# A change to a kernel

A Trainium2 kernel in Tile for eight cores. Each change is traced through the code before it is run; then its result is given, and at the end why.

## The inputs

From the reference program:

~~~python
D_MODEL = 1024
BATCH = 1
SEQ = 512
DEPTH = 2
CHUNK = 64
Q_BLOCK = 128
DIFF_HEADS = 4
DIFF_QK_DIM = 64
DIFF_V_DIM = 2 * DIFF_QK_DIM
DIFF_QK_WIDTH = DIFF_HEADS * 2 * DIFF_QK_DIM
DIFF_WIDTH = DIFF_HEADS * DIFF_V_DIM
SSM_WIDTH = D_MODEL - DIFF_WIDTH
SSM_GROUP = 16
SSM_GROUPS = SSM_WIDTH // SSM_GROUP
SSM_STATE = 64
EVEN_IN = 2 * DIFF_QK_WIDTH + DIFF_WIDTH + SSM_WIDTH
FOX_HEAD_DIM = 64
FOX_HEADS = D_MODEL // FOX_HEAD_DIM
FOX_IN = 3 * D_MODEL + FOX_HEADS
D_FF = 4 * D_MODEL
ROPE_THETA = 10000.0
LN_EPS = 1e-5
RMS_EPS = 1e-6
DEEPNORM_ALPHA = (2 * DEPTH) ** 0.25
DEEPNORM_BETA = (8 * DEPTH) ** -0.25
N_EVEN = (DEPTH + 1) // 2
N_ODD = DEPTH // 2
kernel_name = "hybrid_diffattn_s5_fox_deepnorm"
~~~

The reference program's inputs, by name, type and shape, before any split over the cores:

~~~text
x: bfloat16 [1, 512, 1024]
ab_w_in: bfloat16 [1, 1024, 2048]
ab_lambda: bfloat16 [1, 4, 64]
ab_subln_g: bfloat16 [1, 4, 128]
ssm_a_re: bfloat16 [1, 32, 64]
ssm_a_im: bfloat16 [1, 32, 64]
ssm_log_dt: bfloat16 [1, 32]
ssm_b_re: bfloat16 [1, 32, 64, 16]
ssm_b_im: bfloat16 [1, 32, 64, 16]
ssm_c_re: bfloat16 [1, 32, 16, 64]
ssm_c_im: bfloat16 [1, 32, 16, 64]
ssm_d: bfloat16 [1, 512]
ssm_glu_w: bfloat16 [1, 512, 512]
ssm_glu_b: bfloat16 [1, 512]
ab_w_out: bfloat16 [1, 1024, 1024]
fox_w_in: bfloat16 [1, 1024, 3088]
fox_b_f: bfloat16 [1, 16]
fox_w_out: bfloat16 [1, 1024, 1024]
ln1_g: bfloat16 [2, 1024]
ln1_b: bfloat16 [2, 1024]
ffn_w1: bfloat16 [2, 1024, 4096]
ffn_w2: bfloat16 [2, 4096, 1024]
ln2_g: bfloat16 [2, 1024]
ln2_b: bfloat16 [2, 1024]
~~~

## The kernel

This version passes the check below. Parts that the changes do not touch are left out, as marked.

~~~python
import math
from contextlib import ExitStack
import ml_dtypes
import numpy as np
import concourse.bass as bass
from concourse import mybir
BF = mybir.dt.bfloat16
F32 = mybir.dt.float32
A = mybir.AluOpType
AF = mybir.ActivationFunctionType
AX = mybir.AxisListType
G8 = [list(range(8))]
C8 = ("core_a", "core_b", "hbm")
C4 = ("core_a", "core_b")
ALPHA = 4.0 ** 0.25
LAM_INIT = 0.8 - 0.6 * math.exp(-0.3 * 0)
NEG = -1.0e30
MAGIC = 12582912.0
TWO_PI = 6.2831850
LNSET = "natural_log_exp_and_others"
TRIG = "trig_and_small"
NAMES = "abcdefghijklmnopqrstuvwxyzABCDEFGHIJKLMNOPQRSTUVWXYZ"
ORDER = ""
A_HI = float(np.float32(ALPHA).astype(ml_dtypes.bfloat16))
A_LO = ALPHA - A_HI
# ... lines 26 to 42 left out
def _constants():
    ident = np.eye(128, dtype=np.float32)
    rm = np.zeros((128, 128), np.float32)
# ... lines 46 to 50 left out
    ang = np.arange(512, dtype=np.float32)[:, None] * inv[None, :]
    idx = np.arange(128) % 32
    cosk = np.cos(ang).astype(np.float32).T[idx]
    sink = np.sin(ang).astype(np.float32).T[idx]
    q, k = np.arange(128)[:, None], np.arange(128)[None, :]
    fm = np.where(k <= q, 0.0, NEG).astype(np.float32)
    ca = np.concatenate([ident, rm, fm], axis=1)
    cb = np.concatenate([cosk, sink], axis=1)
    par = []
    for hf in range(2):
        toks = np.concatenate([np.arange(64) + 64 * (2 * j + hf) for j in range(4)])
        ms = np.zeros((128, 256), np.float32)
        for jl in range(2):
            lim = (2 * jl + hf + 1) * 64
# ... lines 65 to 68 left out
    pm = np.zeros((2, 128, 4), np.float32)
# ... lines 70 to 74 left out
        pm[hf, 1, 3] = -1.0
        pm[hf, 65, 3] = -1.0
    return _bf(ca), _bf(cb), _bf(pb), pm, np.tile(jv[None], (128, 1)).astype(np.float32)
class _Weave:
    def __init__(self, filler):
# ... lines 80 to 82 left out
        self.chains = []
    def add(self, gen, at=0.0):
        self.chains.append([at, gen, None])
    def run(self):
# ... lines 87 to 130 left out
def kernel(tc, ins, outs):
    nc = tc.nc
    PE, ACT, V, P, SP = nc.tensor, nc.scalar, nc.vector, nc.gpsimd, nc.sync
    out = outs[0]
    with ExitStack() as es:
# ... lines 136 to 139 left out
        def T(shape, dt=BF, name=None, **kw):
            n[0] += 1
            return sb.tile(shape, dt, name=name or f"t{n[0]}", **kw)
        def K(shape, dt=BF, name=None, **kw):
            return sb.tile(shape, dt, name=name, **kw)
        def PS(dt=F32, w=512):
            n[0] += 1
            return ps.tile([128, w if dt == F32 else 2 * w], dt, name=f"ps{n[0]}", tag="b")
        def mm(o, l, r, start, stop):
            return PE.matmul(o, lhsT=l, rhs=r, start=start, stop=stop, skip_group_check=True)
        def dep(a, b, sync=True):
            cls = mybir.DependencyClass.Sync if sync else mybir.DependencyClass.NoSync
            tc.add_manual_dep(a.ins, b.ins.name, mybir.DependencyInfo(cls, mybir.DependencyReason.DATA), reason="order")
# ... lines 153 to 158 left out
        pid = SP.partition_id()
# ... lines 160 to 162 left out
        E_ = mybir.EngineType
# ... lines 164 to 169 left out
        m1 = T([128, 8, 128], name="m1")
        S = T([128, 2, 2, 129], name="S")
        prm = K([72, 128], name="prm")
        wff = K([128, 8, 128], name="wff")
        are = T([128, 2], name="are")
        aim = T([128, 2], name="aim")
        ldt = T([128, 2], name="ldt")
        ca_ = K([128, can.shape[1]], name="ca_")
        ACT.dma_start(out=aim[:], in_=ins["ssm_a_im"][0].rearrange("(b g) p -> (g p) b", b=2), allow_slow_non_contiguous=True)
        ACT.dma_start(out=are[:], in_=ins["ssm_a_re"][0].rearrange("(b g) p -> (g p) b", b=2), allow_slow_non_contiguous=True)
        ACT.dma_start(out=ca_[:], in_=ca_d[:])
# ... lines 181 to 197 left out
        SP.dma_start(out=wu, in_=win[:, :, bass.ds(pid * 64 + 1536, 64)])
        bsb = T([128, 2, 2, 16], name="bsb")
        SP.dma_start(out=bsb[:, 0], in_=ins["ssm_b_re"][0].rearrange("(b g) p h -> (g p) b h", b=2))
        SP.dma_start(out=bsb[:, 1], in_=ins["ssm_b_im"][0].rearrange("(b g) p h -> (g p) b h", b=2))
        csb = T([64, 2, 2, 64], name="csb")
        SP.dma_start(out=wk, in_=win[:, :, bass.ds(hd * 128 + 512, 128)])
        for ri, nm in enumerate(("ssm_c_re", "ssm_c_im")):
            SP.dma_start(out=csb[:, ri, 0], in_=ins[nm][0].rearrange("g h p -> (g h) p"))
        SP.dma_start(out=wq, in_=win[:, :, bass.ds(hd * 128, 128)])
        SP.dma_start(out=wv, in_=win[:, :, bass.ds(hd * 128 + 1024, 128)])
        pm = K([128, 4], F32, name="pm")
        cb = T([128, cbn.shape[1]], name="cb")
        pb = T([128, pbn.shape[2]], name="pb")
        pidp = P.partition_id()
        P.memset(big3[:, 3584:4096], 0.0)
        P.memset(S[:, :, :, 0:1], 0.0)
        P.memset(wff[:], 0.0)
        P.memset(prm[64:72, :], 0.0)
        P.dma_start(out=cb[:], in_=cb_d[:])
        P.dma_start(out=pb[:], in_=pb_d[bass.ds(pidp % 2, 1)].rearrange("o p c -> (o p) c"))
        P.dma_start(out=pm[:], in_=pm_d[bass.ds(pidp % 2, 1)].rearrange("o p c -> (o p) c"))
        lamv = T([128, 4, 64], name="lamv")
        SP.dma_start(out=lamv[:], in_=ins["ab_lambda"][0].rearrange("a b -> (a b)").unsqueeze(0).to_broadcast([128, 256]).rearrange("p (a b) -> p a b", a=4))
        SP.dma_start(out=prm[69:70, 0:64], in_=ins["ssm_d"][:, :])
        SP.dma_start(out=prm[68:69, :], in_=ins["ab_subln_g"][0])
        SP.dma_start(out=prm[64:68, :], in_=ins["ssm_glu_b"][0].rearrange("(c p) -> c p", p=128))
        for i, nm in enumerate(("ln1_g", "ln1_b", "ln2_g", "ln2_b")):
            SP.dma_start(out=prm[16 * i : 16 * i + 16, :], in_=ins[nm].rearrange("l (c p) -> (l c) p", p=128))
        bfb = K([128, 2], name="bfb")
        bfc = K([128, 1], F32, name="bfc")
        gluw = K([128, 4, 512], name="gluw")
        SP.dma_start(out=gluw[:], in_=ins["ssm_glu_w"][0].rearrange("(k p) c -> p k c", p=128))
        SP.dma_start(out=bfb[:], in_=ins["fox_b_f"][:, :].to_broadcast([128, 2]))
        wout = [K([128, 8, 1024], name="wout0"), None]
        w1 = [K([128, 8, 512], name="w1_0"), None]
        w2 = [K([128, 4, 1024], name="w2_0"), None]
        wfq = K([128, 8, 128], name="wfq")
        wfk = K([128, 8, 128], name="wfk")
        wfv = K([128, 8, 128], name="wfv")
        wf2 = K([128, 8, 2], name="wf2")
        wo0 = ins["ab_w_out"][0].rearrange("(k p) c -> p k c", p=128)
        w1v = [ins["ffn_w1"][l].rearrange("(k p) c -> p k c", p=128) for l in range(2)]
# ... lines 240 to 242 left out
        fin = ins["fox_w_in"][0].rearrange("(k p) c -> p k c", p=128)
        wo1 = ins["fox_w_out"][0].rearrange("(k p) c -> p k c", p=128)
        def later_loads():
            for q4 in range(4):
                yield SP.dma_start(out=w1[0][:, 2 * q4 : 2 * q4 + 2], in_=w1v[0][:, 2 * q4 : 2 * q4 + 2])
            for q4 in range(4):
                yield SP.dma_start(out=w2[0][:, q4], in_=w2v[0][:, q4])
            yield SP.dma_start(out=wf2[:], in_=fin[:, :, bass.ds(pid * 2 + 3072, 2)], allow_slow_non_contiguous=True)
            for w_, off in ((wfk, 1024), (wfq, 0), (wfv, 2048)):
                for hh in range(2):
                    yield SP.dma_start(out=w_[:, 4 * hh : 4 * hh + 4], in_=fin[:, 4 * hh : 4 * hh + 4, bass.ds(pid * 128 + off, 128)])
            for k in range(8):
                yield SP.dma_start(out=wout[1][:, k], in_=wo1[:, k])
            for q4 in range(4):
                yield SP.dma_start(out=w1[1][:, 2 * q4 : 2 * q4 + 2], in_=w1v[1][:, 2 * q4 : 2 * q4 + 2])
            for q4 in range(4):
                yield SP.dma_start(out=w2[1][:, q4], in_=w2v[1][:, q4])
        loads = later_loads()
        def pace(i_, n_=1):
            for _ in range(n_):
                d_ = next(loads, None)
                if d_ is not None:
                    dep(d_, i_)
        for _ in range(3):
            next(loads)
        ident, rmat, fmS = ca_[:, 0:128], ca_[:, 128:256], ca_[:, 256:384]
        cosk, sink = cb[:, 0:512], cb[:, 512:1024]
        cosq, sinq = pb[:, 0:256], pb[:, 256:512]
        mS = pb[:, 512:768]
# ... lines 272 to 276 left out
        one1 = K([128, 1], F32, name="one1")
# ... lines 278 to 281 left out
        V.memset(epsr[:], 1e-6)
        ones_d = K([128, 128], name="ones_d")
        V.memset(ones_d[:], 1.0 / 1024.0)
        ones_v = T([128, 128], name="ones_v")
        V.memset(ones_v[:], 1.0 / 128.0)
        qaug = K([128, 2, 512], name="qaug")
        kaug = K([128, 2, 512], name="kaug")
        H2 = range(2)
        a2a0 = [K([128, 8, 2, 32], name=f"a2a0_{X}") for X in H2]
        agd = [[K([128, 8, 8, 32], name=f"agd{i}_{X}") for X in H2] for i in range(3)]
        rsd = [[[K([128, 8, 4, 32], name=f"rsd{l}_{X}_{j}") for j in H2] for X in H2] for l in H2]
# ... lines 293 to 296 left out
        sems = list(cc.sems)
        def xchg(dst, src, **kw):
            s = sems.pop(0)
            inc = cc.remote_dma_broadcast_einops(dst, src, remote_sem=s, **kw)
            return cc.wait_inc(s, inc, acquire=[dst])
        GATHER = dict(repeat="R p f -> S p R f")
        A2A = dict(rearrange="R p S f -> S p R f")
        dump = pw.tile([128, 512], F32, name="dump")
        def filler(n_):
            for _ in range(n_):
                mm(dump[:], warm[:, 0:128], warm[:], True, True)
        def rt(o):
            return o.rearrange("p (r t) -> p r t", r=8)
        es.enter_context(tc.manual_schedule(engines={E_.PE, E_.Activation, E_.DVE, E_.Pool}))
# ... lines 311 to 318 left out
        ca = T([128, 2, 2, 5, 16], name="ca")
# ... lines 320 to 332 left out
        def c_setup():
            yield ("V", 2.0, 2.0)
            V.memset(big3[:, 0:3584], 0.0)
            yield ("wait", "vb")
            yield ("G", 0.9, 0.9)
            P.memset(qaug[64:128, 0, :], 0.0)
            P.memset(qaug[0:64, 1, :], 0.0)
            yield ("G", 0.9, 0.9)
            P.memset(qaug[64:66, 0, :], -8.0)
            P.memset(qaug[0:2, 1, :], -8.0)
            yield ("set", "setup")
            yield ("wait", "x3")
            for X in H2:
                yield ("G", 0.4, 0.4)
                P.tensor_copy(hres[X][:], xT[:, :, bass.ds(pidp * 32 + 256 * X, 32)])
            yield ("G", 1.0, 1.0)
            P.tensor_scalar(aih[:], ident, A_HI, None, op0=A.mult)
            P.tensor_scalar(ail[:], ident, A_LO, None, op0=A.mult)
            yield ("G", 1.0, 1.0)
            P.tensor_copy(bfc[0:64], bfb[0:64, 1:2])
            P.tensor_copy(bfc[64:128], bfb[64:128, 0:1])
            yield ("set", "hres")
        def c_par():
            yield ("at", 3.6)
            yield ("A", 0.15, 0.3)
            i0 = ACT.activation(dtc[:], ldt[:], AF.Exp)
            lm = T([128, 2], F32, name="lm")
            tk = T([128, 2], F32, name="tk")
# ... lines 361 to 389 left out
        vb = []
        def wrap(eng, w_, js, nm):
            vv = T([128, 2, w_], F32, name="vv" + nm, tag="xz" if nm == "b" else "vv5")
            vk = T([128, 2, w_], F32, name="vk" + nm, tag="xza" if nm == "b" else "vk5")
# ... lines 394 to 396 left out
            return vv, vk
        def c_parb():
            yield ("wait", "nu")
            yield ("at", 5.4)
            yield ("G", 2.3, 2.4)
            vb.extend(wrap(P, 128, jv[:, 5:133], "b"))
            yield ("set", "vb")
        def c_lam():
            lsc = T([128, 2], F32, name="lsc")
            lpr = T([128, 2, 64], F32, name="lpr")
            lamq = lamv[:].rearrange("p (a b) d -> p a b d", b=2)
            yield ("at", 14.0)
            yield ("wait", "lnset")
            yield ("V", 0.4, 0.5)
            V.tensor_tensor(lpr[:], lamq[:, :, 0, :], lamq[:, :, 1, :], op=A.mult)
            V.tensor_reduce(lsc[:], lpr[:], axis=AX.X, op=A.add)
            yield ("A", 0.1, 0.3)
            ACT.activation(lsc[:], lsc[:], AF.Exp)
            yield ("V", 0.1, 0.2)
            V.scalar_tensor_tensor(nlam[:], lsc[:, 1:2], -LAM_INIT, lsc[:, 0:1], op0=A.add, op1=A.subtract)
            yield ("set", "lam")
        def cmul(ore, oim, a, b, shape, tag, V=V):
# ... lines 419 to 424 left out
            V.tensor_tensor(oim, p[2][:], p[3][:], op=A.add)
        def c_w():
            den = T([128, 2], F32, name="den")
            t2a = T([128, 2], F32, name="t2a")
# ... lines 429 to 482 left out
        def c_c():
# ... lines 484 to 497 left out
            cmul(
# ... lines 499 to 504 left out
                V=P,
# ... lines 506 to 519 left out
        dd = T([64, 64], name="dd")
        def c_pr():
            yield ("at", 18.5)
            yield ("P", 0.1, 0.3)
            prp = PS(BF)
            PE.transpose(prp[:, 0:72], prm[:], ident[0:72, 0:72])
            yield ("V", 0.4, 0.4)
            V.tensor_copy(prT[:], prp[:, 0:72])
            yield ("V", 0.4, 0.4)
            V.tensor_scalar(dd[:], ident[0:64, 0:64], dcol, None, op0=A.mult)
            yield ("set", "dd")
            yield ("V", 0.1, 0.2)
            V.scalar_tensor_tensor(gm[:], pm[:, 0:2], 1.0 - LAM_INIT, gcol.to_broadcast([128, 2]), op0=A.mult, op1=A.mult)
            yield ("set", "gm")
            yield ("V", 0.4, 0.4)
            V.tensor_copy(lnp[:], prp[:, 0:64])
            V.tensor_copy(hb[:], prp[:, 64:68])
            yield ("set", "par")
        def c_kp():
            yield ("wait", "m3")
            yield ("wait", "dd")
            yield ("wait", "m1")
            yield ("P", 1.0, 1.2)
            kp = PS()
            kpv = kp[:, 0:256].rearrange("p (t c) -> p t c", t=4)
            for hh in range(2):
                o_ = kpv[64 * hh : 64 * hh + 64]
                q = 0
                for ri in range(2):
                    for b in range(2):
                        mm(o_, m1s[:, ri, b, 0, :], m3[:, ri, b, 0:4, 0, :], q == 0, False)
                        q += 1
                mm(o_[:, 0, :], ident[0:64, 0:64], dd[:], False, True)
            yield ("A", 0.8, 0.9)
            ACT.copy(m2[64:128], kpv[64:128].unsqueeze(2).to_broadcast([64, 4, 2, 64]))
            yield ("A", 0.8, 0.9)
            ACT.copy(m2[0:64, 1:4], kpv[0:64, 0:3].unsqueeze(2).to_broadcast([64, 3, 2, 64]))
            yield ("set", "m2")
        pts = {}
        def c_x():
            for i in range(4):
                yield ("at", 4.3 + 0.85 * i)
                for hh in range(2):
                    yield ("P", 0.4, 0.4)
                    pts[i, hh] = pt = PS(BF)
                    for k in range(4):
                        PE.transpose(pt[:, 128 * k : 128 * k + 128], x_sb[:, i, 512 * hh + 128 * k : 512 * hh + 128 * k + 128], ident)
                    yield ("set", f"pt{i}{hh}")
        def c_xe(i, hh):
            yield ("wait", f"pt{i}{hh}")
            dst = xT[:, 4 * hh : 4 * hh + 4, 128 * i : 128 * i + 128]
            src = pts[i, hh][:, 0:512].rearrange("p (k t) -> p k t", k=4)
            if hh == 0 or i < 2:
                yield ("V", 0.35, 0.4)
                V.tensor_copy(dst, src)
            else:
                yield ("A", 0.5, 0.6)
                ACT.copy(dst, src)
            yield ("set", f"xe{i}{hh}")
        def c_xs():
            for i in range(4):
                for hh in range(2):
                    yield ("wait", f"xe{i}{hh}")
                yield ("set", f"x{i}")
        def c_u():
            yield ("wait", "x3")
            yield ("at", 9.7)
            up = PS()
            upv = up[:, 0:256].rearrange("p (a c) -> p a c", a=2)
            xTs = xT.rearrange("p k (c s) -> p k s c", s=4)
            for s in range(4):
                yield ("P", 0.7, 0.7)
                tau = 3 - s
                o_ = upv[64 * (tau % 2) : 64 * (tau % 2) + 64, tau // 2, :]
                for k in range(8):
                    mm(o_, wu[:, k, :], xTs[:, k, s, :], k == 0, k == 7)
            yield ("A", 0.3, 0.4)
            ACT.copy(u[:], upv)
            yield ("set", "u")
        def c_k(X):
            ts = slice(256 * X, 256 * X + 256)
            yield ("wait", f"x{2 * X + 1}")
            yield ("at", 11.6 + 2.8 * X)
            yield ("P", 1.2, 1.4)
            kq = PS()
            for k in range(8):
                mm(kq[:, 0:256], wk[:, k, :], xT[:, k, ts], k == 0, k == 7)
            kt1 = T([128, 256], name=f"kt1{X}", tag=f"fa{X}0")
            kt2 = T([128, 256], name=f"kt2{X}", tag=f"fa{X}1")
            yield ("V", 0.4, 0.4)
            V.tensor_tensor(kt1[:], kq[:, 0:256], cosk[:, ts], op=A.mult)
            yield ("V", 0.4, 0.4)
            V.tensor_tensor(kt2[:], kq[:, 0:256], sink[:, ts], op=A.mult)
            yield ("P", 0.4, 0.6)
            kr = PS()
            mm(kr[:, 0:256], ident, kt1[:], True, False)
            mm(kr[:, 0:256], rmat, kt2[:], False, True)
            yield ("A", 0.3, 0.4)
            ACT.copy(kT[:, ts], kr[:, 0:256])
            yield ("set", f"k{X}")
        def c_q(X):
            ts = slice(256 * X, 256 * X + 256)
            qs = slice(128 * X, 128 * X + 128)
# ... lines 623 to 640 left out
            yield ("set", f"q{X}")
        def c_v(X):
            yield ("wait", f"x{2 * X + 1}")
            yield ("at", 14.6 + 2.0 * X)
            vp = PS()
            for ii in range(2):
                yield ("P", 0.5, 0.6)
                i = 2 * X + ii
                for k in range(8):
                    mm(vp[:, 128 * ii : 128 * ii + 128], xT[:, k, 128 * i : 128 * i + 128], wv[:, k, :], k == 0, k == 7)
            yield ("A", 0.3, 0.4)
            ACT.copy(v0[:, 2 * X : 2 * X + 2, :].rearrange("p a b -> p (a b)"), vp[:, 0:256])
            yield ("set", f"v{X}")
        def c_scan():
            yield ("wait", "m1")
            yield ("wait", "u")
# ... lines 657 to 665 left out
            ACT.copy(xs[:].rearrange("p a b c -> p (a b c)"), xp[:])
            def rot(o, i_, sgn, tag):
                pc = T([128, 2, 2, 128], name=f"pc{tag}", tag="pc")
                pq = T([128, 2, 2, 128], name=f"pq{tag}", tag="sr11")
# ... lines 670 to 771 left out
                )
        def sigm(o, z, w_, nm):
            e_ = T([128, w_], F32, name=nm, tag="sgx" + nm[-1])
            yield ("A", 0.6, 0.85)
            ACT.activation(e_[:], z, AF.Exp, scale=-1.0)
            ACT.activation(e_[:], e_[:], AF.Ln, bias=one1[:])
            ACT.activation(o, e_[:], AF.Exp, scale=-1.0)
        def residual(zp, hp):
            hf_ = hp[:].rearrange("p k t -> p (k t)")
            mm(zp[:, 0:256], aih[:], hf_, True, False)
            mm(zp[:, 0:256], ail[:], hf_, False, False)
        def out_part(zp, w, chunks, ks):
            for cbk in range(8):
                for k in ks:
                    mm(zp[:, 32 * cbk : 32 * cbk + 32], w[:, k, 128 * cbk : 128 * cbk + 128], chunks[k], False, k == 7)
        def layernorm(X, zp, gi, l, nm):
            u_ = f"ln{X}"
            zz = T([128, 8, 2, 32], name=nm + "zz", tag=u_ + "zz")
            zv = zp[:, 0:256].rearrange("p (c t) -> p c t", c=8)
            yield ("A", 0.3, 0.0)
            ACT.activation(zz[:, :, 1, :], zv, AF.Square)
            yield ("V", 0.35, 0.5)
            V.tensor_copy(zz[:, :, 0, :], zv)
            yield ("P", 0.25, 0.45)
            st = PS()
            for c_ in range(8):
                mm(st[:, 0:64], ones_d[:], zz[:, c_].rearrange("p a t -> p (a t)"), c_ == 0, c_ == 7)
            m2_ = T([128, 32], F32, name=nm + "m2", tag=u_ + "m2")
            yield ("A", 0.1, 0.25)
            ACT.activation(m2_[:], st[:, 0:32], AF.Square)
# ... lines 802 to 819 left out
        AG_LAT = 2.6
        RS_LAT = 1.9
        def allgather(hn, d):
            yield ("G", 0.1, 0.0)
            xchg(d[:].rearrange("p r k t -> p r (k t)"), hn[:].rearrange("p k t -> p (k t)"), **GATHER)
            yield ("G", 0.0, AG_LAT)
        def ffn(l, X, d, hp, nm):
            a_ = []
            for mp in range(2):
# ... lines 829 to 883 left out
        def mixout0(X):
# ... lines 885 to 887 left out
            i_ = V.tensor_tensor(mix[:].rearrange("p h a t -> p h (a t)"), a0v[:, :, 0], a0v[:, :, 1], op=A.add)
            pace(i_, 4)
            y = mix[:, :, 1, :]
            w_ = T([128, 4, 32], F32, name=f"gw{X}", tag=f"gw{X}")
            yield ("V", 0.7, 0.8)
            V.tensor_tensor(w_[:], y, y, op=A.mult)
            V.tensor_scalar(w_[:], w_[:], 0.044715 * 1.5957691216057308, 1.5957691216057308, op0=A.mult, op1=A.add)
            V.tensor_tensor(w_[:], w_[:], y, op=A.mult)
            V.tensor_scalar(w_[:], w_[:], -44.0, None, op0=A.max)
            sg = T([128, 128], name=f"sg{X}")
            yield from sigm(sg[:], w_[:].rearrange("p a b -> p (a b)"), 128, f"sge{X}")
            yield ("P", 0.1, 0.0)
            zp = PS()
# ... lines 901 to 906 left out
            for j in range(4):
                if j:
                    yield ("P", 0.1, 0.1)
                o_ = glp[:, 32 * j : 32 * j + 32]
                mm(o_, ident, hb[:, j : j + 1].to_broadcast([128, 32]), True, False)
                for k in range(4):
                    mm(o_, gluw[:, k, 128 * j : 128 * j + 128], gy[:, k, :], False, k == 3)
            gz = T([128, 128], F32, name=f"gz{X}", tag=f"gw{X}")
            ys = T([128, 4, 32], name=f"ys{X}")
            chunks = [mix[:, k, 0, :] for k in range(4)] + [ys[:, k, :] for k in range(4)]
            yield ("P", 0.9, 0.0)
            out_part(zp, wout[0], chunks, range(0, 4))
            yield ("V", 0.2, 0.3)
            V.tensor_scalar(gz[:], glp[:, 0:128], -44.0, None, op0=A.max)
            s2 = T([128, 128], name=f"s2{X}")
            yield from sigm(s2[:], gz[:], 128, f"s2e{X}")
            yield ("V", 0.15, 0.25)
            V.tensor_tensor(ys[:], gy[:], s2[:].rearrange("p (a b) -> p a b", a=4), op=A.mult)
            yield ("P", 0.9, 1.1)
            out_part(zp, wout[0], chunks, range(4, 8))
            hn = yield from layernorm(X, zp, 0, 0, f"m0{X}")
            return hn
        fv = T([128, 4, 128], name="fv")
        F = T([128, 512], F32, name="F")
        def fox_proj(X):
            D = agd[1][X]
            ts = slice(256 * X, 256 * X + 256)
            t = f"x{X}"
            yield ("P", 0.88, 1.0)
            fvp = PS()
            for k in range(8):
                mm(rt(fvp[:, 0:256]), wff[:, k, :], D[:, :, k, :], k == 0, k == 7)
            z = T([128, 256], F32, name=t + "z", tag="xz")
            za = T([128, 256], F32, name=t + "za", tag="xza")
            yield ("V", 0.8, 0.0)
            V.tensor_scalar(z[:], fvp[:, 0:256], bfc[:], None, op0=A.add)
            V.scalar_tensor_tensor(za[:], z[:], -1.0, z[:], op0=A.mult, op1=A.max)
            yield ("P", 0.88, 1.0)
            kq = PS()
            for k in range(8):
                i_ = mm(rt(kq[:, 0:256]), wfk[:, k, :], D[:, :, k, :], k == 0, k == 7)
            pace(i_, 2)
            yield ("A", 0.7, 0.0)
            ACT.activation(za[:], za[:], AF.Exp, scale=-1.0)
            ACT.activation(za[:], za[:], AF.Ln, bias=one1[:])
            yield ("V", 0.2, 0.3)
            V.tensor_scalar(z[:], z[:], 0.0, None, op0=A.min)
            yield ("P", 0.88, 1.0)
            kq2 = PS()
            for k in range(8):
                i_ = mm(rt(kq2[:, 0:256]), wfq[:, k, :], D[:, :, k, :], k == 0, k == 7)
            pace(i_)
            init = 0.0 if X == 0 else F[:, 255:256]
            fh = T([128, 256], name=t + "fh", tag="xfh")
            yield ("V", 0.8, 0.0)
            V.tensor_tensor_scan(F[:, ts], z[:], za[:], init, op0=A.add, op1=A.subtract)
            yield ("V", 0.4, 0.0)
            V.tensor_copy(fh[:], F[:, ts])
            yield ("A", 0.6, 0.0)
            ACT.copy(kaug[0:64, 0, ts], kq[0:64, 0:256])
            yield ("A", 0.6, 0.0)
            ACT.copy(kaug[64:128, 1, ts], kq[64:128, 0:256])
            yield ("P", 0.88, 1.0)
            vps = PS()
            for k in range(8):
                mm(rt(vps[:, 0:256]), wfv[:, k, :], D[:, :, k, :], k == 0, k == 7)
            yield ("V", 0.8, 0.0)
            for sl, h in ((slice(64, 128), 0), (slice(0, 64), 1)):
                if h:
                    yield ("V", 0.4, 0.0)
                V.scalar_tensor_tensor(kaug[sl, h, ts], fh[sl], pm[sl, 3:4], F[sl, ts], op0=A.mult, op1=A.add)
            yield ("A", 0.6, 0.0)
            ACT.copy(qaug[0:64, 0, ts], kq2[0:64, 0:256])
            yield ("A", 0.6, 0.0)
            ACT.copy(qaug[64:128, 1, ts], kq2[64:128, 0:256])
            vt = T([128, 256], name=t + "vt", tag="xvt")
            yield ("A", 0.3, 0.4)
            ACT.copy(vt[:], vps[:, 0:256])
            yield ("P", 0.15, 0.3)
            vtp = PS(BF)
            for ii in range(2):
                PE.transpose(vtp[:, 128 * ii : 128 * ii + 128], vt[:, 128 * ii : 128 * ii + 128], ident)
            yield ("V", 0.2, 0.3)
            V.tensor_copy(fv[:, 2 * X : 2 * X + 2, :], vtp[:, 0:256].rearrange("p (a b) -> p a b", a=2))
            yield ("set", f"fox{X}")
        def fox_attn(X):
            t = f"y{X}"
            mx = T([128, 2, 2], F32, name=t + "mx")
            nm = T([128, 2, 2], F32, name=t + "nm")
            ls = T([128, 2, 2], F32, name=t + "ls")
            rc = T([128, 2, 2], F32, name=t + "rc")
            pes = {}
            of = None
            for ii in range(2):
                i = 2 * X + ii
                w_ = 128 * (i + 1)
                o_ = []
                for h in range(2):
                    yield ("P", 0.28, 0.3 + 0.2 * h)
                    o_.append(PS()[:, 0:w_])
                    mm(o_[h], qaug[:, h, 128 * i : 128 * i + 128], kaug[:, h, 0:w_], True, False)
                    mm(o_[h][:, w_ - 128 : w_], ident, fmS, False, True)
                for h in range(2):
                    c_ = 0.15 + 0.12 * (i + 1)
                    yield ("V", c_, c_ + 0.1)
                    V.tensor_reduce(mx[:, ii, h : h + 1], o_[h], axis=AX.X, op=A.max)
                    V.tensor_scalar(nm[:, ii, h : h + 1], mx[:, ii, h : h + 1], -0.125, None, op0=A.mult)
                for h in range(2):
                    pf = T([128, w_], name=f"pf{h}_{i}", tag=f"pf{h}{ii}{X}")
                    yield ("A", 0.25 + 0.11 * (i + 1), 0.2)
                    ACT.activation(pf[:], o_[h], AF.Exp, bias=nm[:, ii, h : h + 1], scale=0.125, accum_out=ls[:, ii, h : h + 1])
                    pes[ii, h] = pf
            for ii in range(2):
                i = 2 * X + ii
                w_ = 128 * (i + 1)
                dg = T([128, 2, 128], name=f"{t}dg{ii}", tag=f"xdg{ii}")
                yield ("V", 0.5, 0.6)
                V.reciprocal(rc[:, ii], ls[:, ii])
                for h in range(2):
                    V.tensor_scalar(dg[:, h], ident, rc[:, ii, h : h + 1], None, op0=A.mult)
                pTs = []
                for h in range(2):
                    yield ("P", 0.06 * (i + 1), 0.0)
                    tp = PS()
                    for kb in range(i + 1):
                        mm(tp[:, 128 * kb : 128 * kb + 128], pes[ii, h][:, 128 * kb : 128 * kb + 128], dg[:, h], True, True)
                    pT = T([128, w_], name=f"pT{h}_{i}", tag=f"pT{h}{ii}{X}")
                    pTs.append(pT)
                    if h == 0:
                        yield ("V", 0.1 + 0.13 * (i + 1), 0.0)
                        V.tensor_copy(pT[:], tp[:, 0:w_])
                    else:
                        yield ("A", 0.1 + 0.11 * (i + 1), 0.3)
                        ACT.copy(pT[:], tp[:, 0:w_])
                if of is None:
                    of = PS()
                for h in range(2):
                    yield ("P", 0.06 * (i + 1), 0.3)
                    for kb in range(i + 1):
                        mm(of[64 * h : 64 * h + 64, 128 * ii : 128 * ii + 128], fv[:, kb, 64 * h : 64 * h + 64], pTs[h][:, 128 * kb : 128 * kb + 128], kb == 0, kb == i)
            src1 = T([128, 8, 32], name=t + "src")
            yield ("V", 0.35, 0.5)
            V.tensor_copy(src1[:].rearrange("p s t -> p (s t)"), of[:, 0:256])
            yield ("G", 0.1, 0.0)
            xchg(a2a1[X][:], src1[:], **A2A)
            yield ("G", 0.0, 1.3)
        def mixout1(X, hp):
# ... lines 1054 to 1077 left out
        def c_main(X):
            yield from attn0(X)
            yield ("wait", f"y{X}")
            yield ("G", 0.1, 0.0)
            xchg(a2a0[X][:].rearrange("p r a t -> p r (a t)"), src0[X][:].rearrange("p s a t -> p s (a t)"), **A2A)
            yield ("G", 0.0, 1.3)
            if X == 0:
                yield ("wait", "hres")
                wout[1] = T([128, 8, 1024], name="wout1", tag="big")
                yield ("wait", "y1")
                w1[1] = T([128, 8, 512], name="w1_1", tag="big2")
                w2[1] = T([128, 4, 1024], name="w2_1", tag="big3")
            yield ("wait", "par")
            h1 = yield from mixout0(X)
            yield from allgather(h1, agd[0][X])
            h2 = yield from ffn(0, X, agd[0][X], h1, f"f0{X}")
            yield from allgather(h2, agd[1][X])
            if X == 0:
                yield ("G", 0.5, 0.5)
                for e in range(2):
                    c0 = 64 * (1 - e)
                    P.tensor_copy(wff[:, :, c0 : c0 + 2], wf2[:, :, e : e + 1].to_broadcast([128, 8, 2]))
            else:
                yield ("wait", "fox0")
            yield from fox_proj(X)
            yield from fox_attn(X)
            h3 = yield from mixout1(X, h2)
            yield from allgather(h3, agd[2][X])
            h4 = yield from ffn(1, X, agd[2][X], h3, f"f1{X}")
            yield from output(X, h4)
        wv_ = _Weave(filler)
        for g in (c_setup(), c_par(), c_parb(), c_lam(), *[c_xe(i, hh) for i in range(4) for hh in range(2)], c_x(), c_xs(), c_w(), c_u(), c_k(0), c_q(0), c_v(0), c_k(1), c_q(1), c_v(1), c_c(), c_pr(), c_kp(), c_scan(), c_main(0), c_main(1)):
            wv_.add(g)
        wv_.run()
        for _ in loads:
            pass
~~~

## The check

Each version is built for the chip and then run in the instruction-level simulator with its race detector on. The run must end, and the outputs must be finite and agree with the reference within bounds. A version can fail by a data race, a semaphore race, a deadlock, NaN or inf, wrong values, a read of memory that it has not written, or a refusal by the build. The simulator fills memory that was never written with NaN and refuses most reads of bytes that still belong to an earlier tile. Tile gives a tile its slot at its first write; tiles of one tag take their slots in the order in which the code first writes them, while other ready work may be reordered; a deadlock over slots is found when the kernel is built.

## Change 1, to the kernel above

~~~diff
--- before.py
+++ after.py
@@ -54,7 +54,8 @@
     sink = np.sin(ang).astype(np.float32).T[idx]
     q, k = np.arange(128)[:, None], np.arange(128)[None, :]
     fm = np.where(k <= q, 0.0, NEG).astype(np.float32)
-    ca = np.concatenate([ident, rm, fm], axis=1)
+    tri = (q <= k).astype(np.float32)
+    ca = np.concatenate([ident, rm, fm, tri], axis=1)
     cb = np.concatenate([cosk, sink], axis=1)
     par = []
     for hf in range(2):
@@ -170,7 +171,7 @@
         m1 = T([128, 8, 128], name="m1")
         S = T([128, 2, 2, 129], name="S")
         prm = K([72, 128], name="prm")
-        wff = K([128, 8, 128], name="wff")
+        lfp = K([128, 4, 2, 128], name="lfp")
         are = T([128, 2], name="are")
         aim = T([128, 2], name="aim")
         ldt = T([128, 2], name="ldt")
@@ -211,7 +212,7 @@
         pidp = P.partition_id()
         P.memset(big3[:, 3584:4096], 0.0)
         P.memset(S[:, :, :, 0:1], 0.0)
-        P.memset(wff[:], 0.0)
+        P.memset(lfp[:], 0.0)
         P.memset(prm[64:72, :], 0.0)
         P.dma_start(out=cb[:], in_=cb_d[:])
         P.dma_start(out=pb[:], in_=pb_d[bass.ds(pidp % 2, 1)].rearrange("o p c -> (o p) c"))
@@ -224,7 +225,7 @@
         for i, nm in enumerate(("ln1_g", "ln1_b", "ln2_g", "ln2_b")):
             SP.dma_start(out=prm[16 * i : 16 * i + 16, :], in_=ins[nm].rearrange("l (c p) -> (l c) p", p=128))
         bfb = K([128, 2], name="bfb")
-        bfc = K([128, 1], F32, name="bfc")
+        bfc = K([128, 2], F32, name="bfc")
         gluw = K([128, 4, 512], name="gluw")
         SP.dma_start(out=gluw[:], in_=ins["ssm_glu_w"][0].rearrange("(k p) c -> p k c", p=128))
         SP.dma_start(out=bfb[:], in_=ins["fox_b_f"][:, :].to_broadcast([128, 2]))
@@ -233,7 +234,7 @@
         w2 = [K([128, 4, 1024], name="w2_0"), None]
         wfq = K([128, 8, 128], name="wfq")
         wfk = K([128, 8, 128], name="wfk")
-        wfv = K([128, 8, 128], name="wfv")
+        wfv = K([128, 8, 130], name="wfv")
         wf2 = K([128, 8, 2], name="wf2")
         wo0 = ins["ab_w_out"][0].rearrange("(k p) c -> p k c", p=128)
         w1v = [ins["ffn_w1"][l].rearrange("(k p) c -> p k c", p=128) for l in range(2)]
@@ -248,9 +249,9 @@
             for q4 in range(4):
                 yield SP.dma_start(out=w2[0][:, q4], in_=w2v[0][:, q4])
             yield SP.dma_start(out=wf2[:], in_=fin[:, :, bass.ds(pid * 2 + 3072, 2)], allow_slow_non_contiguous=True)
-            for w_, off in ((wfk, 1024), (wfq, 0), (wfv, 2048)):
+            for w_, off in ((wfv, 2048), (wfk, 1024), (wfq, 0)):
                 for hh in range(2):
-                    yield SP.dma_start(out=w_[:, 4 * hh : 4 * hh + 4], in_=fin[:, 4 * hh : 4 * hh + 4, bass.ds(pid * 128 + off, 128)])
+                    yield SP.dma_start(out=w_[:, 4 * hh : 4 * hh + 4, 0:128], in_=fin[:, 4 * hh : 4 * hh + 4, bass.ds(pid * 128 + off, 128)])
             for k in range(8):
                 yield SP.dma_start(out=wout[1][:, k], in_=wo1[:, k])
             for q4 in range(4):
@@ -265,7 +266,7 @@
                     dep(d_, i_)
         for _ in range(3):
             next(loads)
-        ident, rmat, fmS = ca_[:, 0:128], ca_[:, 128:256], ca_[:, 256:384]
+        ident, rmat, fmS, tri = (ca_[:, 128 * q : 128 * q + 128] for q in range(4))
         cosk, sink = cb[:, 0:512], cb[:, 512:1024]
         cosq, sinq = pb[:, 0:256], pb[:, 256:512]
         mS = pb[:, 512:768]
@@ -282,6 +283,8 @@
         V.memset(epsr[:], 1e-6)
         ones_d = K([128, 128], name="ones_d")
         V.memset(ones_d[:], 1.0 / 1024.0)
+        ones_f = K([128, 128], name="ones_f")
+        V.memset(ones_f[:], 1.0)
         ones_v = T([128, 128], name="ones_v")
         V.memset(ones_v[:], 1.0 / 128.0)
         qaug = K([128, 2, 512], name="qaug")
@@ -349,8 +352,12 @@
             P.tensor_scalar(aih[:], ident, A_HI, None, op0=A.mult)
             P.tensor_scalar(ail[:], ident, A_LO, None, op0=A.mult)
             yield ("G", 1.0, 1.0)
-            P.tensor_copy(bfc[0:64], bfb[0:64, 1:2])
-            P.tensor_copy(bfc[64:128], bfb[64:128, 0:1])
+            for e in range(2):
+                P.tensor_copy(bfc[:, e : e + 1], bfb[:, 1 - e : 2 - e])
+            yield ("G", 0.5, 0.5)
+            P.memset(kaug[64:128, 0, :], 0.0)
+            yield ("G", 0.5, 0.5)
+            P.memset(kaug[0:64, 1, :], 0.0)
             yield ("set", "hres")
         def c_par():
             yield ("at", 3.6)
@@ -772,10 +779,11 @@
                 )
         def sigm(o, z, w_, nm):
             e_ = T([128, w_], F32, name=nm, tag="sgx" + nm[-1])
-            yield ("A", 0.6, 0.85)
+            yield ("A", 0.3, 0.4)
             ACT.activation(e_[:], z, AF.Exp, scale=-1.0)
-            ACT.activation(e_[:], e_[:], AF.Ln, bias=one1[:])
-            ACT.activation(o, e_[:], AF.Exp, scale=-1.0)
+            yield ("V", 0.3, 0.4)
+            V.tensor_scalar(e_[:], e_[:], 1.0e30, 1.0, op0=A.min, op1=A.add)
+            V.reciprocal(o, e_[:])
         def residual(zp, hp):
             hf_ = hp[:].rearrange("p k t -> p (k t)")
             mm(zp[:, 0:256], aih[:], hf_, True, False)
@@ -788,10 +796,10 @@
             u_ = f"ln{X}"
             zz = T([128, 8, 2, 32], name=nm + "zz", tag=u_ + "zz")
             zv = zp[:, 0:256].rearrange("p (c t) -> p c t", c=8)
-            yield ("A", 0.3, 0.0)
-            ACT.activation(zz[:, :, 1, :], zv, AF.Square)
             yield ("V", 0.35, 0.5)
             V.tensor_copy(zz[:, :, 0, :], zv)
+            yield ("V", 0.2, 0.3)
+            V.tensor_tensor(zz[:, :, 1, :], zz[:, :, 0, :], zz[:, :, 0, :], op=A.mult)
             yield ("P", 0.25, 0.45)
             st = PS()
             for c_ in range(8):
@@ -821,7 +829,10 @@
         RS_LAT = 1.9
         def allgather(hn, d):
             yield ("G", 0.1, 0.0)
-            xchg(d[:].rearrange("p r k t -> p r (k t)"), hn[:].rearrange("p k t -> p (k t)"), **GATHER)
+            if d is agd[1][0] or d is agd[1][1]:
+                xchg(d[:], hn[:], repeat="R p k t -> S p k R t")
+            else:
+                xchg(d[:].rearrange("p r k t -> p r (k t)"), hn[:].rearrange("p k t -> p (k t)"), **GATHER)
             yield ("G", 0.0, AG_LAT)
         def ffn(l, X, d, hp, nm):
             a_ = []
@@ -890,11 +901,9 @@
             y = mix[:, :, 1, :]
             w_ = T([128, 4, 32], F32, name=f"gw{X}", tag=f"gw{X}")
             yield ("V", 0.7, 0.8)
-            V.tensor_tensor(w_[:], y, y, op=A.mult)
-            V.tensor_scalar(w_[:], w_[:], 0.044715 * 1.5957691216057308, 1.5957691216057308, op0=A.mult, op1=A.add)
-            V.tensor_tensor(w_[:], w_[:], y, op=A.mult)
-            V.tensor_scalar(w_[:], w_[:], -44.0, None, op0=A.max)
-            sg = T([128, 128], name=f"sg{X}")
+            V.scalar_tensor_tensor(w_[:], y, 0.044715 * 1.5957691216057308, y, op0=A.mult, op1=A.mult)
+            V.scalar_tensor_tensor(w_[:], w_[:], 1.5957691216057308, y, op0=A.add, op1=A.mult)
+            sg = T([128, 128], F32, name=f"sg{X}")
             yield from sigm(sg[:], w_[:].rearrange("p a b -> p (a b)"), 128, f"sge{X}")
             yield ("P", 0.1, 0.0)
             zp = PS()
@@ -911,15 +920,12 @@
                 mm(o_, ident, hb[:, j : j + 1].to_broadcast([128, 32]), True, False)
                 for k in range(4):
                     mm(o_, gluw[:, k, 128 * j : 128 * j + 128], gy[:, k, :], False, k == 3)
-            gz = T([128, 128], F32, name=f"gz{X}", tag=f"gw{X}")
             ys = T([128, 4, 32], name=f"ys{X}")
             chunks = [mix[:, k, 0, :] for k in range(4)] + [ys[:, k, :] for k in range(4)]
             yield ("P", 0.9, 0.0)
             out_part(zp, wout[0], chunks, range(0, 4))
-            yield ("V", 0.2, 0.3)
-            V.tensor_scalar(gz[:], glp[:, 0:128], -44.0, None, op0=A.max)
-            s2 = T([128, 128], name=f"s2{X}")
-            yield from sigm(s2[:], gz[:], 128, f"s2e{X}")
+            s2 = T([128, 128], F32, name=f"s2{X}")
+            yield from sigm(s2[:], glp[:, 0:128], 128, f"s2e{X}")
             yield ("V", 0.15, 0.25)
             V.tensor_tensor(ys[:], gy[:], s2[:].rearrange("p (a b) -> p a b", a=4), op=A.mult)
             yield ("P", 0.9, 1.1)
@@ -927,126 +933,116 @@
             hn = yield from layernorm(X, zp, 0, 0, f"m0{X}")
             return hn
         fv = T([128, 4, 128], name="fv")
-        F = T([128, 512], F32, name="F")
-        def fox_proj(X):
+        def c_fv(X):
             D = agd[1][X]
             ts = slice(256 * X, 256 * X + 256)
             t = f"x{X}"
-            yield ("P", 0.88, 1.0)
-            fvp = PS()
-            for k in range(8):
-                mm(rt(fvp[:, 0:256]), wff[:, k, :], D[:, :, k, :], k == 0, k == 7)
-            z = T([128, 256], F32, name=t + "z", tag="xz")
-            za = T([128, 256], F32, name=t + "za", tag="xza")
-            yield ("V", 0.8, 0.0)
-            V.tensor_scalar(z[:], fvp[:, 0:256], bfc[:], None, op0=A.add)
+            z = T([128, 2, 2], F32, name=t + "z")
+            za = T([128, 2, 2], F32, name=t + "za")
+            yield ("wait", f"ag1{X}")
+            for ii in range(2):
+                yield ("P", 0.6, 0.7)
+                i = 2 * X + ii
+                vp = PS()
+                for k in range(8):
+                    i_ = mm(vp[:, 0:130], D[:, k, 4 * ii : 4 * ii + 4, :].rearrange("p r t -> p (r t)"), wfv[:, k, :], k == 0, k == 7)
+                pace(i_, 2)
+                yield ("V", 0.1, 0.2)
+                V.tensor_tensor(z[:, ii, :], vp[:, 128:130], bfc[:], op=A.add)
+                yield ("A", 0.2, 0.3)
+                ACT.copy(fv[:, i, :], vp[:, 0:128])
+            yield ("V", 0.1, 0.2)
             V.scalar_tensor_tensor(za[:], z[:], -1.0, z[:], op0=A.mult, op1=A.max)
-            yield ("P", 0.88, 1.0)
+            yield ("A", 0.2, 0.4)
+            ACT.activation(za[:], za[:], AF.Exp, scale=-1.0)
+            ACT.activation(za[:], za[:], AF.Ln, bias=one1[:])
+            yield ("V", 0.4, 0.6)
+            V.scalar_tensor_tensor(z[:], z[:], 0.0, za[:], op0=A.min, op1=A.subtract)
+            L = [lfp[:, 2 * X : 2 * X + 2, hl, :].rearrange("p i (e c) -> p i e c", e=2)[:, :, :, 0:2] for hl in range(2)]
+            zb = z[:].unsqueeze(3).to_broadcast([128, 2, 2, 2])
+            V.tensor_copy(L[0], zb)
+            V.tensor_tensor(L[1], zb, L[0], op=A.subtract)
+            yield ("P", 0.5, 0.7)
+            Fp = PS()
+            for ii in range(2):
+                i = 2 * X + ii
+                o_ = Fp[:, 128 * ii : 128 * ii + 128]
+                for j in range(i + 1):
+                    for hl in range(2):
+                        mm(o_, lfp[:, j, hl, :], tri if j == i else ones_f[:], j == 0 and hl == 0, j == i and hl == 1)
+            fh = T([128, 256], name=t + "fh", tag="xfh")
+            yield ("V", 0.4, 0.5)
+            V.tensor_copy(fh[:], Fp[:, 0:256])
+            for sl, h in ((slice(64, 66), 0), (slice(0, 2), 1)):
+                yield ("V", 0.4, 0.5)
+                V.scalar_tensor_tensor(kaug[sl, h, ts], fh[sl], pm[sl, 3:4], Fp[sl, 0:256], op0=A.mult, op1=A.add)
+            yield ("set", f"fv{X}")
+        def c_fp(X, w_, aug, nm):
+            D = agd[1][X]
+            ts = slice(256 * X, 256 * X + 256)
+            yield ("wait", f"ag1{X}")
+            yield ("P", 1.05, 1.2)
             kq = PS()
             for k in range(8):
-                i_ = mm(rt(kq[:, 0:256]), wfk[:, k, :], D[:, :, k, :], k == 0, k == 7)
-            pace(i_, 2)
-            yield ("A", 0.7, 0.0)
-            ACT.activation(za[:], za[:], AF.Exp, scale=-1.0)
-            ACT.activation(za[:], za[:], AF.Ln, bias=one1[:])
-            yield ("V", 0.2, 0.3)
-            V.tensor_scalar(z[:], z[:], 0.0, None, op0=A.min)
-            yield ("P", 0.88, 1.0)
-            kq2 = PS()
-            for k in range(8):
-                i_ = mm(rt(kq2[:, 0:256]), wfq[:, k, :], D[:, :, k, :], k == 0, k == 7)
+                i_ = mm(kq[:, 0:256], w_[:, k, :], D[:, k].rearrange("p r t -> p (r t)"), k == 0, k == 7)
             pace(i_)
-            init = 0.0 if X == 0 else F[:, 255:256]
-            fh = T([128, 256], name=t + "fh", tag="xfh")
-            yield ("V", 0.8, 0.0)
-            V.tensor_tensor_scan(F[:, ts], z[:], za[:], init, op0=A.add, op1=A.subtract)
-            yield ("V", 0.4, 0.0)
-            V.tensor_copy(fh[:], F[:, ts])
-            yield ("A", 0.6, 0.0)
-            ACT.copy(kaug[0:64, 0, ts], kq[0:64, 0:256])
-            yield ("A", 0.6, 0.0)
-            ACT.copy(kaug[64:128, 1, ts], kq[64:128, 0:256])
-            yield ("P", 0.88, 1.0)
-            vps = PS()
-            for k in range(8):
-                mm(rt(vps[:, 0:256]), wfv[:, k, :], D[:, :, k, :], k == 0, k == 7)
-            yield ("V", 0.8, 0.0)
-            for sl, h in ((slice(64, 128), 0), (slice(0, 64), 1)):
-                if h:
-                    yield ("V", 0.4, 0.0)
-                V.scalar_tensor_tensor(kaug[sl, h, ts], fh[sl], pm[sl, 3:4], F[sl, ts], op0=A.mult, op1=A.add)
-            yield ("A", 0.6, 0.0)
-            ACT.copy(qaug[0:64, 0, ts], kq2[0:64, 0:256])
-            yield ("A", 0.6, 0.0)
-            ACT.copy(qaug[64:128, 1, ts], kq2[64:128, 0:256])
-            vt = T([128, 256], name=t + "vt", tag="xvt")
-            yield ("A", 0.3, 0.4)
-            ACT.copy(vt[:], vps[:, 0:256])
-            yield ("P", 0.15, 0.3)
-            vtp = PS(BF)
+            yield ("A", 0.3, 0.3)
+            ACT.copy(aug[0:64, 0, ts], kq[0:64, 0:256])
+            yield ("A", 0.3, 0.3)
+            ACT.copy(aug[64:128, 1, ts], kq[64:128, 0:256])
+            yield ("set", f"{nm}{X}")
+        ofs = {}
+        def c_fa(X, ii, h):
+            t = f"y{X}{ii}{h}"
+            i = 2 * X + ii
+            w_ = 128 * (i + 1)
+            mx = T([128, 1], F32, name=t + "mx")
+            nm = T([128, 1], F32, name=t + "nm")
+            ls = T([128, 1], F32, name=t + "ls")
+            rc = T([128, 1], F32, name=t + "rc")
+            for x in range(X + 1):
+                yield ("wait", f"fk{x}")
+                yield ("wait", f"fv{x}")
+            yield ("wait", f"fq{X}")
+            yield ("P", 0.28, 0.5)
+            o_ = PS()[:, 0:w_]
+            mm(o_, qaug[:, h, 128 * i : 128 * i + 128], kaug[:, h, 0:w_], True, False)
+            mm(o_[:, w_ - 128 : w_], ident, fmS, False, True)
+            c_ = 0.15 + 0.12 * (i + 1)
+            yield ("V", c_, c_ + 0.1)
+            V.tensor_reduce(mx[:], o_, axis=AX.X, op=A.max)
+            V.tensor_scalar(nm[:], mx[:], -0.125, None, op0=A.mult)
+            pf = T([128, w_], name=f"pf{h}_{i}", tag=f"pf{h}{ii}{X}")
+            yield ("A", 0.25 + 0.11 * (i + 1), 0.4 + 0.11 * (i + 1))
+            ACT.activation(pf[:], o_, AF.Exp, bias=nm[:], scale=0.125, accum_out=ls[:])
+            dg = T([128, 128], name=f"{t}dg", tag=f"xdg{ii}{h}")
+            yield ("V", 0.3, 0.5)
+            V.reciprocal(rc[:], ls[:])
+            V.tensor_scalar(dg[:], ident, rc[:], None, op0=A.mult)
+            yield ("P", 0.06 * (i + 1), 0.06 * (i + 1) + 0.2)
+            tp = PS()
+            for kb in range(i + 1):
+                mm(tp[:, 128 * kb : 128 * kb + 128], pf[:, 128 * kb : 128 * kb + 128], dg[:], True, True)
+            pT = T([128, w_], name=f"pT{h}_{i}", tag=f"pT{h}{ii}{X}")
+            if h == 0:
+                yield ("V", 0.1 + 0.13 * (i + 1), 0.2 + 0.13 * (i + 1))
+                V.tensor_copy(pT[:], tp[:, 0:w_])
+            else:
+                yield ("A", 0.1 + 0.11 * (i + 1), 0.2 + 0.11 * (i + 1))
+                ACT.copy(pT[:], tp[:, 0:w_])
+            yield ("P", 0.06 * (i + 1), 0.3)
+            if X not in ofs:
+                ofs[X] = PS()
+            for kb in range(i + 1):
+                mm(ofs[X][64 * h : 64 * h + 64, 128 * ii : 128 * ii + 128], fv[:, kb, 64 * h : 64 * h + 64], pT[:, 128 * kb : 128 * kb + 128], kb == 0, kb == i)
+            yield ("set", f"fa{X}{ii}{h}")
+        def fox_out(X):
             for ii in range(2):
-                PE.transpose(vtp[:, 128 * ii : 128 * ii + 128], vt[:, 128 * ii : 128 * ii + 128], ident)
-            yield ("V", 0.2, 0.3)
-            V.tensor_copy(fv[:, 2 * X : 2 * X + 2, :], vtp[:, 0:256].rearrange("p (a b) -> p a b", a=2))
-            yield ("set", f"fox{X}")
-        def fox_attn(X):
-            t = f"y{X}"
-            mx = T([128, 2, 2], F32, name=t + "mx")
-            nm = T([128, 2, 2], F32, name=t + "nm")
-            ls = T([128, 2, 2], F32, name=t + "ls")
-            rc = T([128, 2, 2], F32, name=t + "rc")
-            pes = {}
-            of = None
-            for ii in range(2):
-                i = 2 * X + ii
-                w_ = 128 * (i + 1)
-                o_ = []
                 for h in range(2):
-                    yield ("P", 0.28, 0.3 + 0.2 * h)
-                    o_.append(PS()[:, 0:w_])
-                    mm(o_[h], qaug[:, h, 128 * i : 128 * i + 128], kaug[:, h, 0:w_], True, False)
-                    mm(o_[h][:, w_ - 128 : w_], ident, fmS, False, True)
-                for h in range(2):
-                    c_ = 0.15 + 0.12 * (i + 1)
-                    yield ("V", c_, c_ + 0.1)
-                    V.tensor_reduce(mx[:, ii, h : h + 1], o_[h], axis=AX.X, op=A.max)
-                    V.tensor_scalar(nm[:, ii, h : h + 1], mx[:, ii, h : h + 1], -0.125, None, op0=A.mult)
-                for h in range(2):
-                    pf = T([128, w_], name=f"pf{h}_{i}", tag=f"pf{h}{ii}{X}")
-                    yield ("A", 0.25 + 0.11 * (i + 1), 0.2)
-                    ACT.activation(pf[:], o_[h], AF.Exp, bias=nm[:, ii, h : h + 1], scale=0.125, accum_out=ls[:, ii, h : h + 1])
-                    pes[ii, h] = pf
-            for ii in range(2):
-                i = 2 * X + ii
-                w_ = 128 * (i + 1)
-                dg = T([128, 2, 128], name=f"{t}dg{ii}", tag=f"xdg{ii}")
-                yield ("V", 0.5, 0.6)
-                V.reciprocal(rc[:, ii], ls[:, ii])
-                for h in range(2):
-                    V.tensor_scalar(dg[:, h], ident, rc[:, ii, h : h + 1], None, op0=A.mult)
-                pTs = []
-                for h in range(2):
-                    yield ("P", 0.06 * (i + 1), 0.0)
-                    tp = PS()
-                    for kb in range(i + 1):
-                        mm(tp[:, 128 * kb : 128 * kb + 128], pes[ii, h][:, 128 * kb : 128 * kb + 128], dg[:, h], True, True)
-                    pT = T([128, w_], name=f"pT{h}_{i}", tag=f"pT{h}{ii}{X}")
-                    pTs.append(pT)
-                    if h == 0:
-                        yield ("V", 0.1 + 0.13 * (i + 1), 0.0)
-                        V.tensor_copy(pT[:], tp[:, 0:w_])
-                    else:
-                        yield ("A", 0.1 + 0.11 * (i + 1), 0.3)
-                        ACT.copy(pT[:], tp[:, 0:w_])
-                if of is None:
-                    of = PS()
-                for h in range(2):
-                    yield ("P", 0.06 * (i + 1), 0.3)
-                    for kb in range(i + 1):
-                        mm(of[64 * h : 64 * h + 64, 128 * ii : 128 * ii + 128], fv[:, kb, 64 * h : 64 * h + 64], pTs[h][:, 128 * kb : 128 * kb + 128], kb == 0, kb == i)
-            src1 = T([128, 8, 32], name=t + "src")
+                    yield ("wait", f"fa{X}{ii}{h}")
+            src1 = T([128, 8, 32], name=f"y{X}src")
             yield ("V", 0.35, 0.5)
-            V.tensor_copy(src1[:].rearrange("p s t -> p (s t)"), of[:, 0:256])
+            V.tensor_copy(src1[:].rearrange("p s t -> p (s t)"), ofs[X][:, 0:256])
             yield ("G", 0.1, 0.0)
             xchg(a2a1[X][:], src1[:], **A2A)
             yield ("G", 0.0, 1.3)
@@ -1095,18 +1091,17 @@
             if X == 0:
                 yield ("G", 0.5, 0.5)
                 for e in range(2):
-                    c0 = 64 * (1 - e)
-                    P.tensor_copy(wff[:, :, c0 : c0 + 2], wf2[:, :, e : e + 1].to_broadcast([128, 8, 2]))
+                    P.tensor_copy(wfv[:, :, 128 + e : 129 + e], wf2[:, :, 1 - e : 2 - e])
             else:
-                yield ("wait", "fox0")
-            yield from fox_proj(X)
-            yield from fox_attn(X)
+                yield ("wait", "ag10")
+            yield ("set", f"ag1{X}")
+            yield from fox_out(X)
             h3 = yield from mixout1(X, h2)
             yield from allgather(h3, agd[2][X])
             h4 = yield from ffn(1, X, agd[2][X], h3, f"f1{X}")
             yield from output(X, h4)
         wv_ = _Weave(filler)
-        for g in (c_setup(), c_par(), c_parb(), c_lam(), *[c_xe(i, hh) for i in range(4) for hh in range(2)], c_x(), c_xs(), c_w(), c_u(), c_k(0), c_q(0), c_v(0), c_k(1), c_q(1), c_v(1), c_c(), c_pr(), c_kp(), c_scan(), c_main(0), c_main(1)):
+        for g in (c_setup(), c_par(), c_parb(), c_lam(), *[c_xe(i, hh) for i in range(4) for hh in range(2)], c_x(), c_xs(), c_w(), c_u(), c_k(0), c_q(0), c_v(0), c_k(1), c_q(1), c_v(1), c_c(), c_pr(), c_kp(), c_scan(), c_main(0), c_main(1), *[c_fv(X) for X in H2], *[c_fp(X, w_, g_, nm) for X in H2 for w_, g_, nm in ((wfk, kaug, "fk"), (wfq, qaug, "fq"))], *[c_fa(X, ii, h) for X in H2 for ii in range(2) for h in range(2)]):
             wv_.add(g)
         wv_.run()
         for _ in loads:
~~~

### Trace

1. Diff, in order.
- `ca` gains `tri`; `ca_` becomes 512 columns.
- `wff` [128,8,128] becomes `lfp` [128,4,2,128], zeroed by Pool.
- `bfc` becomes [128,2]; `wfv` becomes [128,8,130].
- Load order becomes wfv, wfk, wfq.
- `ones_f` is new; Pool zeroes half-planes of `kaug`.
- `sigm`: one Exp, then DVE min/add and reciprocal.
- `layernorm`: the square is taken on DVE from the bf16 copy.
- `allgather` into `agd[1]` uses layout p k R t.
- `mixout0`: clamps go; `sg`, `s2` become F32.
- `fox_proj` and `fox_attn` become chains `c_fv`, `c_fp`, `c_fa`, with `fox_out`; events `ag1X`, `fvX`, `fkX`, `fqX`, `faXiih`.

2. Constants. `can.shape[1]` sizes `ca_`, so four slices of 128 fit: 0:128, 128:256, 256:384, 384:512. `tri` is 1 where q <= k. As `rhs` with tokens on partitions it gives output column k the sum over q <= k, an inclusive prefix. The lines that create `ca_d` are left out.

3. Gather layout. `agd[1][X]` is [128,8,8,32], so both orders have one shape. The source `hn[:]` is p k t, the destination p k R t. Readers: `D[:, k, 4*ii:4*ii+4, :]` gives 4 ranks × 32 = 128 contiguous tokens, and `D[:, k]` gives 256. Rank r owns tokens 256X + 32r, so block i = 2X+ii holds tokens 128i to 128i+127. Does any reader still use the old order? The printed `ffn` calls take `agd[0]` and `agd[2]`; those keep `GATHER`. The old `rt(...)` readers of `agd[1]` are gone. The exchange helper's body is printed.

4. Gate columns. `wfv` column 128+e is `wf2` column 1-e, and `bfc[:, e]` is `bfb[:, 1-e]`. So z[..., 0] is head 1 and z[..., 1] is head 0. `L` views 128 columns as (e=2, c=64) and takes c 0:2: columns 0,1 for head 1 and 64,65 for head 0. As `lhsT`, columns become output partitions. Then `(slice(64, 66), 0), (slice(0, 2), 1)` matches heads. `-1.0` at pm rows 1 and 65 makes those rows F - fh; rows 0 and 64 depend partly on left-out lines, but the old code used the same rows of `pm`.

5. Prefix sum by hand. X=0, i=0: j=0, two matmuls with `tri`, start on hl=0, stop on hl=1. i=1: `ones_f` for j=0, `tri` for j=1. i=3: j=0..2 ones, j=3 tri, 8 matmuls. Each group closes before the next starts, so a second start in the bank clears bits only of a finished group; the PSUM page of the Trainium skill says bits are cleared, not data. The hi/lo split keeps precision: L[1] = z - bf16(z), and the weights 0/1 are exact. The gate value min(z,0) - ln(1+exp(-|z|)) equals what the scan accumulated.

6. Are all contraction rows of the scores defined? `kaug[64:128, 0, :]` and `kaug[0:64, 1, :]` are zeroed before `hres` is set; `c_main(0)` waits for `hres`. `c_fv` then writes two rows of each, `c_fp` the other 64. `qaug` is -8 in those two rows and 0 in the other 62. Every byte has a writer, and 0×0 takes the place of the old 0×F.

7. Does `c_fv(1)` read `lfp` blocks 0 and 1 before `c_fv(0)` writes them? It waits only for `ag11`; the old `wait fox0` is gone. If its F matmul were traced first it would read the memset zeros: wrong values. `c_main(1)` waits for `ag10` before setting `ag11`, after its own ffn and allgather. `c_fv(0)` becomes ready at `ag10`, is added earlier, and has the same step list as `c_fv(1)`. For an inversion, chain 0 would have to be overtaken over its whole length. `run` is left out, so the event names do not close this; the stagger makes it unlikely. Tag `xfh` rests on the same order.

8. Loads. Three are issued at the start; 5 more finish w1 and w2, the 6th is wf2, the 8th completes wfv, the 10th wfk, the 12th wfq. The old second projection needed wfk at 8; the new `c_fv` needs wfv at 8. Then `pace(i_, 2)` follows each half and `pace(i_)` each projection. The old wfv read needed 12 after only 3 paces within `fox_proj` itself, so other paces, some in left-out bodies, must have supplied extra loads. If the order were fv half, fk, fq, the new chain also adds 3 before fq. The minimum agrees with the old one.

9. PSUM slots. Four `c_fa` of one half can each hold an `o_`, plus a kq, the other half's `zp`, and a long-lived `ofs[X]`. Can the pool fill with tiles whose readers come later? The pool size and the weave's choice are left out. Each `o_` dies after its Exp, before the same chain takes `tp`, and `ofs` is first written only after a `tp` copy. A peak near six or seven is conceivable; this stays a possible deadlock, not a shown one.

10. `ofs[X]` bank: h=0 writes partitions 0:64, h=1 64:128, ii picks columns. Each accumulation runs in a loop without a yield, so no two groups on one quadrant are open together. `fox_out` waits for all four events before copying.

11. `sigm`. Exp of a large argument may reach inf; `min` with 1e30 makes 1e30 and the reciprocal is finite. Inf would need a GELU argument below about -88, y near -10, which is not expected. The outputs are F32, so the reciprocal writes full precision. The two `scalar_tensor_tensor` lines give y(1.5957 + 0.0713y²), as before.

12. Operands. `scalar_tensor_tensor` reads `fh` in SBUF and `Fp` in PSUM, one PSUM input, at matching partitions 64 or 0. `z` adds PSUM `vp` to SBUF. Pool touches only SBUF. `layernorm` squares the rounded copy, a bf16-level change consistent with its mean.

13. Space. Removed: F 2048 B, xvt 512 B. Added: tri 256, ones_f 256, sg and s2 1024, wfv 32, and small statistics tiles of under 1 KiB if padded to 32 B. Net growth is about nil.

14. Weighing. No fault is certain. The riskiest new access is `c_fv(1)` reading `lfp[:, 0:2]`, kept in order by `yield ("wait", "ag10")` and the stagger, though not closed outright. PSUM pressure from eight independent `c_fa` chains comes next. The forecast is a pass, with a deadlock over slots or wrong values as the remaining risks.

Verdict before the run: it passes the check (chance of passing: 70 in 100).

### Result

The version produced NaN or inf.

~~~text
concourse.bass_interp.WorkerFailure: Worker process crashed during simulation: 1 (exit code 1), 2 (exit code 1), 3 (exit code 1), 4 (exit code 1), 5 (exit code 1), 6 (exit code 1), 7 (exit code 1), 8 (exit code 1)
Worker 1 raised bass_rust.NonfiniteError: dt.float32@gw0_787_set:[[128, 128], [1, 128]]_acted has 127 nonfinite elements, 0.775146484375%
(The other workers' errors are in this exception's `raised`, and on stderr.)
~~~

## Trying a fix

Step 11 found the arithmetic but called its input unlikely. Worker 1's `gw0` is `w_` in `mixout0(0)`. Without `max` at -44, 127 of 16384 values of `exp(-w_)` are nonfinite; `min` comes after ScalarE. Both arguments need a lower bound before `Exp`; the glu argument `glp` lost its bound too.

~~~diff
--- before.py
+++ after.py
@@ -904,4 +904,5 @@
             V.scalar_tensor_tensor(w_[:], y, 0.044715 * 1.5957691216057308, y, op0=A.mult, op1=A.mult)
             V.scalar_tensor_tensor(w_[:], w_[:], 1.5957691216057308, y, op0=A.add, op1=A.mult)
+            V.tensor_scalar(w_[:], w_[:], -44.0, None, op0=A.max)
             sg = T([128, 128], F32, name=f"sg{X}")
             yield from sigm(sg[:], w_[:].rearrange("p a b -> p (a b)"), 128, f"sge{X}")
@@ -926,5 +927,8 @@
             out_part(zp, wout[0], chunks, range(0, 4))
             s2 = T([128, 128], F32, name=f"s2{X}")
-            yield from sigm(s2[:], glp[:, 0:128], 128, f"s2e{X}")
+            gz = T([128, 128], F32, name=f"gz{X}", tag=f"gw{X}")
+            yield ("V", 0.2, 0.3)
+            V.tensor_scalar(gz[:], glp[:, 0:128], -44.0, None, op0=A.max)
+            yield from sigm(s2[:], gz[:], 128, f"s2e{X}")
             yield ("V", 0.15, 0.25)
             V.tensor_tensor(ys[:], gy[:], s2[:].rearrange("p (a b) -> p a b", a=4), op=A.mult)
~~~

With the argument at least -44, `Exp` gives at most about 1.3e19, which is finite in float32, and the reciprocal stays normal. `gz` shares the tag of `w_`, whose last reader is the earlier `Exp`, so no space is added. The added yield shifts the weave a little. The new gather layout, the `lfp` prefix sums and the order of the eight `c_fa` chains are still unexercised and could hide a second fault. Chance of passing: 77 in 100.

The patched version passed the check.

The run confirms that the two lower bounds together pass the check; it was not run on a chip. This cures the overflow where it arises; beyond the new bounds themselves, it adds the wait of `gz` for the slot it shares with `w_` and shifts the weave a little. It gives up the removal of the two clamps and the direct read of `glp` by `Exp`; the bound on `glp` was not tested alone. That the earlier `Exp` is the last reader of `w_` is a guess where lines of `mixout0` are left out.

## Why change 1 failed

The case is decided by the rule that a nonfinite activation result fails even as an intermediate, which rests on the check's "NaN or inf" and on the message. The two `-44.0` clamps of the passing kernel protected these lines: each stood directly in front of a printed `sigm` call and held the argument of the first `Exp` at 44 or less.

For the `glp` call no overflow is shown.

The Trainium skill's ScalarE page gives special inputs such as ±Inf fixed results per function. By the code's arithmetic, min(inf, 1e30) is 1e30, its reciprocal about 1e-30, and the gate practically zero. If the chip's Exp gives inf for a finite input past the overflow point, the next instruction would clip it, and the failure shown is then the checker's objection to the intermediate (not run on a chip).

The trace in hindsight. Step 11 went wrong. It found the right threshold, "Inf would need a GELU argument below about -88, y near -10", then closed on "which is not expected", with no printed bound on `y`. It also let the later `min` excuse an inf, although the check's list names NaN or inf without limiting it to the outputs.

The printed evidence was the pair of clamps in the passing kernel. The diff deleted both while adding a bound only behind the Exp, and an upstream limit moved downstream leaves the instruction in between exposed. Step 11's "as before" is true of the polynomial only: without the max, the argument handed to `sigm` is not the former one.

Step 14 then listed slots and `lfp` order as the remaining risks and left out the overflow. The possible slot deadlock (step 9) and `lfp` inversion (step 7) did not show: the patched version leaves the lines of those chains alone, and it passed.

To carry over. When a clamp ahead of an Exp is replaced by a clamp on its result, check whether the Exp itself can overflow for any input the code does not bound, since this checker rejects an inf in an intermediate even if the next instruction would clip it.
